# A change to a kernel

A Trainium2 kernel in raw Bass. Each change is traced through the code before it is run; then its result is given, and at the end why.

## The inputs

From the reference program:

~~~python
D_MODEL = 1024
BATCH = 1
SEQ = 256
DEPTH = 2
MEM_LEN = 256
N_BRANCHES = 4
MIX_WIDTH = D_MODEL // N_BRANCHES
HEAD_DIM = 64
MIX_HEADS = MIX_WIDTH // HEAD_DIM
NSA_CMP_LEN = 32
NSA_CMP_STRIDE = 16
NSA_SLC_LEN = 64
NSA_TOP_N = 8
NSA_WINDOW = 512
Q_BLOCK = 128
FORCE_BONUS = 1e4
N_BUCKETS = 32
MAX_DISTANCE = 128
RET_CHUNK = 128
ROPE_BASE = 10000.0
RET_NORM_EPS = 1e-5
RWKV_DECAY_LORA = 32
RWKV_AAA_LORA = 32
RWKV_GATE_LORA = 64
RWKV_GN_EPS = 64e-5
RWKV_SIZES = (MIX_WIDTH, MIX_WIDTH, MIX_WIDTH, RWKV_DECAY_LORA, RWKV_AAA_LORA, RWKV_GATE_LORA)
RWKV_COLS = sum(RWKV_SIZES)
CONV_WIDTH = 3
XA_HEADS = 4
XA_HEAD_DIM = D_MODEL // XA_HEADS
D_FF = 4 * D_MODEL
IN_SIZES = (MIX_WIDTH, 6 * HEAD_DIM, 3 * MIX_HEADS, 4 * MIX_WIDTH, RWKV_COLS, 3 * MIX_WIDTH, N_BRANCHES * D_MODEL)
IN_COLS = sum(IN_SIZES)
RMS_EPS = 1e-6
NEG_INF = -1e30
DEPTH_2 = 1
D_MIX = D_MODEL
SB_HEAD_DIM = 64
D_SB = D_MIX // 2
SB_HEADS = D_SB // SB_HEAD_DIM
BLOCK_Q = 128
LRU_BLOCKS = 4
def setup_inputs(seed=0):
    out = dict(first_inputs(seed))
    for name, value in second_inputs(seed + 1).items():
        if name != "x":
            out[name + "_2"] = value
    return out
def setup_inputs(seed=0):
    import zlib
    import numpy as np
    out = dict(_drawn_inputs(seed))
    spreads = {}
    factors = {'nsa_cmp_pe': 4.692,
     'ret_norm_g': 5.121,
     'rwkv_w2': 3.081,
     'rwkv_a0': 2.768,
     'rwkv_k_k': 5.525,
     'rwkv_k_a': 4.495,
     'rwkv_ln_g': 5.468,
     'rwkv_ln_b': 5.367,
     'ln_xa_pre': 2.763,
     'ln_xa_post': 2.814,
     'ln_mlp_pre': 2.766,
     'ln_mlp_post': 2.922,
     'q_norm_g_2': 8.0,
     'k_norm_g_2': 6.375,
     'lru_conv_b_2': 6.573,
     'lru_wa_2': 2.692,
     'lru_ba_2': 22.869,
     'lru_bx_2': 8.0,
     'conf_dw_b_2': 5.305,
     'conf_ln_g_2': 4.628,
     'conf_ln_b_2': 64.0,
     'conf_pw_b_2': 6.47,
     'norm2_g_2': 4.125}
    for name, (base, spread) in spreads.items():
        noise = np.random.default_rng([zlib.crc32(name.encode()), seed]).standard_normal(out[name].shape)
        drawn = base * np.exp(spread * noise) if base else spread * noise
        out[name] = jnp.asarray(drawn.astype(out[name].dtype))
    for name, factor in factors.items():
        out[name] = (out[name] * factor).astype(out[name].dtype)
    return out
~~~

## The kernel

This version passes the check below. Parts that the changes do not touch are left out, as marked.

~~~python
import math
from contextlib import ExitStack
import numpy as np
import concourse.bass as bass
from concourse import mybir
F32 = mybir.dt.float32
ALU = mybir.AluOpType
ACT = mybir.ActivationFunctionType
AX = mybir.AxisListType
MUL, ADD, SUB, MAX = ALU.mult, ALU.add, ALU.subtract, ALU.max
RING = 4
PIECE = 4096
ARENA = 22300
NEG = -1e30
class Cols:
    def __init__(self, items):
        self.at, self.n = {}, 0
        for name, n in items:
            self.at[name] = (self.n, n)
            self.n += n
SHAPE_COLS = Cols([("ident", 128), ("rev", 128), ("rot", 128), ("bones", 128), ("ones", 128),
                   ("tri_ge", 128), ("s_lt_t", 128), ("s_le_t", 128), ("bdiag", 128),
                   ("cos", 256), ("sin", 256), ("lev", 7 * 128), ("rowf", 2), ("eps6", 1), ("eps5", 1), ("eps64", 1)])
ONCE_COLS = Cols([("causal", 384), ("onehot", 512), ("dec", 4 * 384)])
LAYER_ITEMS = [("g_mix", 8), ("g_xa", 8), ("g_mem", 8), ("g_mlp", 8), ("pe", 32), ("ret_g", 2),
               ("mu", 7), ("w0", 2), ("a0", 2), ("k_k", 2), ("k_a", 2), ("r_k", 2), ("ln_g", 2),
               ("ln_b", 2), ("w2", 256), ("a2", 256), ("g2", 256), ("conv", 6)]
PAR_COLS = Cols([(f"{n}{l}", c) for l in range(2) for n, c in LAYER_ITEMS]
                + [("rel", 4), ("g1", 8), ("g2n", 8), ("qg", 1), ("kg", 1), ("cw", 8), ("cb", 2),
                   ("wa", 256), ("wx", 256), ("ba", 2), ("bx", 2), ("lam", 2), ("dw", 62), ("db", 2),
                   ("lng", 2), ("lnb", 2), ("pw", 512), ("pb", 2), ("og", 8), ("rt", 288)])
def shape_constants():
    c = np.zeros((128, SHAPE_COLS.n), np.float32)
    once = np.zeros((128, ONCE_COLS.n), np.float32)
    def put(name, a):
        arr, cols = (c, SHAPE_COLS) if name in SHAPE_COLS.at else (once, ONCE_COLS)
        o, n = cols.at[name]
        arr[:a.shape[0], o:o + n] = a
    p = np.arange(128)
    eye = np.eye(128, dtype=np.float32)
    put("ident", eye)
    put("rev", eye[::-1])
    rot = np.zeros((128, 128), np.float32)
    for m in range(128):
        d = m % 64
        if d < 32:
            rot[m + 32, m] = -1.0
        else:
            rot[m - 32, m] = 1.0
    put("rot", rot)
    blk = (p[:, None] // 64 == p[None, :] // 64).astype(np.float32)
    put("bones", blk)
    put("bdiag", blk)
    put("ones", np.ones((128, 128), np.float32))
    put("tri_ge", (p[:, None] >= p[None, :]).astype(np.float32))
    put("s_lt_t", (p[:, None] < p[None, :]).astype(np.float32))
    put("s_le_t", (p[:, None] <= p[None, :]).astype(np.float32))
    half = 32
    inv = (np.float32(10000.0) ** (-np.arange(half, dtype=np.float32) / np.float32(half))).astype(np.float32)
    ang = np.arange(256, dtype=np.float32)[:, None] * inv[None, :]
    put("cos", np.cos(ang).astype(np.float32).T[p % 32])
    put("sin", np.sin(ang).astype(np.float32).T[p % 32])
    m = np.arange(384)
    put("causal", np.where(m[None, :] > 128 + p[:, None], np.float32(NEG), np.float32(0)))
    lev = np.zeros((128, 7, 128), np.float32)
    for i in range(7):
        s = 1 << i
        a, b = p[:, None], p[None, :]
        lev[:, i, :] = (a // (2 * s) == b // (2 * s)) & (a % (2 * s) < s) & (b % (2 * s) >= s)
    put("lev", lev.reshape(128, -1))
    dist = np.maximum(255 - np.arange(512), 0)
    nf = np.maximum(dist, 1).astype(np.float32)
    large = 16 + (np.log(nf / np.float32(16)) / np.float32(math.log(8.0)) * np.float32(16)).astype(np.int32)
    bucket = np.where(dist < 16, dist, np.minimum(large, 31))
    put("onehot", (np.arange(32)[:, None] == bucket[None, :]).astype(np.float32))
    put("rowf", np.stack([(p >= 31), np.ones(128)], 1).astype(np.float32))
    dec = np.zeros((128, 4, 384), np.float64)
    for h in range(4):
        lg = math.log(1.0 - 2.0 ** (-5.0 - h))
        for c0, (s0, t0, n) in ((0, (0, 0, 256)), (256, (128, 128, 128))):
            d = (t0 + np.arange(n))[None, :] - (s0 + p)[:, None]
            dec[:, h, c0:c0 + n] = np.where(d >= 0, np.exp(np.maximum(d, 0) * lg) * 0.125, 0.0)
    put("dec", dec.reshape(128, -1).astype(np.float32))
    for nm, v in (("eps6", 1e-6), ("eps5", 1e-5), ("eps64", 64e-5)):
        put(nm, np.full((128, 1), v, np.float32))
    return c, once
def in_columns():
    q = list(range(0, 256))
    kc, vc, ks, vs, kw, vw = [list(range(256 + 64 * i, 320 + 64 * i)) for i in range(6)]
    g = list(range(640, 652))
    r = 652
    w = 1676
    c = 2572
    return [q + kc + vc + ks + ks,
            kw + kw + vs + vw + g,
            list(range(r, r + 512)),
            list(range(r + 768, r + 1024)) + list(range(r + 512, r + 768)),
            list(range(w, w + 512)),
            list(range(w + 512, w + 896)),
            list(range(c, c + 512)),
            list(range(c + 512, c + 768))] + [list(range(3340 + 512 * i, 3852 + 512 * i)) for i in range(8)]
def piece_widths():
    out = []
    for _ in range(2):
        cols = in_columns()
        out += [8 * len(cols[0]), 8 * len(cols[1]), PIECE]
        out += [8 * len(c) for c in cols[2:]]
        out += [PIECE] * 2 + [PIECE] * 2
        out += [PIECE] * 8
        out += [PIECE] * 16
    out += [PIECE] * 5 + [PIECE] * 2 + [PIECE] * 96
    return out
class Stream:
    def __init__(self, key):
        self.key, self.n, self.ops = key, 0, []
    def put(self, fn, deps, inc=True):
        self.ops.append((tuple(d for d in deps if d is not None), fn, inc))
        if inc:
            self.n += 1
        return (self.key, self.n)
    def now(self):
        return (self.key, self.n) if self.n else None
    def play(self, eng, sems):
        seen = {}
        for deps, fn, inc in self.ops:
            need = {}
            for k, v in deps:
                need[k] = max(need.get(k, 0), v)
            for k, v in need.items():
                if seen.get(k, 0) < v:
                    eng.wait_ge(sems[k], v)
                    seen[k] = v
            if fn is None:
                continue
            ins = fn(eng)
            if inc:
                ins.then_inc(sems[self.key], 1)
def build(nc, W, CS, CO, PR, GB, x_in, mem_in, out, scratch, dbg):
    ctx = ExitStack()
    with ctx:
        def sb(name, n):
            return ctx.enter_context(nc.sbuf_tensor(name, [128, n], F32))
        ring = sb("ring", RING * PIECE)
        cst = sb("cst", SHAPE_COLS.n)
        par = sb("par", PAR_COLS.n)
        X = sb("resid", 2048)
        hT = sb("hT", 2048)
        memT = sb("memT", 2048)
        biasM = sb("biasM", 4 * 384)
        arena = sb("arena", ARENA)
        psum = ctx.enter_context(nc.psum_tensor("psum", [128, 8, 512], F32))
        P, A, V, G, S, D = (Stream(k) for k in "PAVGSD")
        sems = {k: ctx.enter_context(nc.semaphore(f"s_{k}")) for k in "PAVGSD"}
        dma_n = {}
        def dma(stream, key, dst, src, deps=()):
            if key not in sems:
                sems[key] = ctx.enter_context(nc.semaphore(f"s_{key}"))
                dma_n[key] = 0
            dma_n[key] += 16
            sem = sems[key]
            stream.put(lambda e: e.dma_start(dst, src).then_inc(sem, 16), deps, inc=False)
            return (key, dma_n[key])
        def C(name):
            o, n = SHAPE_COLS.at[name]
            return cst[:, o:o + n]
        def R(name):
            o, n = PAR_COLS.at[name]
            return par[:, o:o + n]
        def vt(o, a, b, op, *deps):
            return V.put(lambda e: e.tensor_tensor(o, a, b, op), (V.now(), *deps))
        def vs(o, a, s1, s2, op0, op1, *deps):
            if s2 is None:
                return V.put(lambda e: e.tensor_scalar(o, a, s1, None, op0), (V.now(), *deps))
            return V.put(lambda e: e.tensor_scalar(o, a, s1, s2, op0, op1), (V.now(), *deps))
        def vst(o, a, s, b, op0, op1, *deps):
            return V.put(lambda e: e.scalar_tensor_tensor(out=o, in0=a, scalar=s, in1=b, op0=op0, op1=op1),
                         (V.now(), *deps))
        def vc(o, a, *deps):
            return V.put(lambda e: e.tensor_copy(o, a), (V.now(), *deps))
        def vr(o, a, op, *deps):
            return V.put(lambda e: e.tensor_reduce(o, a, AX.X, op), (V.now(), *deps))
        def vrec(o, a, *deps):
            return V.put(lambda e: e.reciprocal(o, a), (V.now(), *deps))
        def vset(o, v, *deps):
            return V.put(lambda e: e.memset(o, v), (V.now(), *deps))
        def act(o, a, f, *deps, bias=0.0, scale=1.0, acc=None):
            if acc is None:
                return A.put(lambda e: e.activation(o, a, f, bias=bias, scale=scale), (A.now(), *deps))
            return A.put(lambda e: e.activation(o, a, f, bias=bias, scale=scale, accum_out=acc), (A.now(), *deps))
        def ac(o, a, *deps):
            return A.put(lambda e: e.activation(o, a, ACT.Copy), (A.now(), *deps))
        def mm(o, pairs, *deps, start=True, stop=True, skip=False):
            n = len(pairs)
            for i, (a, b) in enumerate(pairs):
                tok = P.put(lambda e, a=a, b=b, i=i: e.matmul(o, a, b, start=start and i == 0,
                                                              stop=stop and i == n - 1, skip_group_check=skip),
                            deps if i == 0 else (), inc=i == n - 1)
            return tok
        def tr(o, a, *deps):
            return P.put(lambda e: e.transpose(o, a, C("ident")), deps)
        free = [(i, None) for i in range(8)]
        def bank():
            return free.pop(0)
        def give(b, tok):
            free.append((b, tok))
        widths = piece_widths()
        wr = {"n": 0, "o": 0, "free": [None] * RING, "held": [False] * RING}
        def weight():
            i = wr["n"]
            s = i % RING
            assert not wr["held"][s]
            n = widths[i]
            wr["n"], wr["held"][s] = i + 1, True
            o = wr["o"]
            wr["o"] += 128 * n
            dst = ring[:, s * PIECE:s * PIECE + n]
            src = bass.AP(tensor=W.tensor, offset=o, ap=[[n, 128], [1, n]])
            tok = dma(S, f"w{s}", dst, src, (wr["free"][s],))
            return s, dst, tok
        def done(s, tok):
            wr["held"][s] = False
            wr["free"][s] = tok
        ar = {"n": 0}
        def al(*dims):
            n = int(np.prod(dims))
            o = ar["n"]
            ar["n"] += n
            ar["m"] = max(ar.get("m", 0), ar["n"])
            v = arena[:, o:o + n]
            if len(dims) == 2:
                v = v.rearrange("p (a b) -> p a b", a=dims[0])
            if len(dims) == 3:
                v = v.rearrange("p (a b c) -> p a b c", a=dims[0], b=dims[1])
            return v
        def again(ap, c):
            dims = "p a b -> p (a b)"
            return ap.rearrange(dims)[:, 512 * c:512 * c + 512].rearrange("p (h n) -> p h n", h=4)
        def barrier():
            toks = [q.now() for q in (P, A, V, G)]
            for q in (P, A, V, G, D):
                q.put(None, toks, inc=False)
            ar["n"] = 0
        def dump(name, ap):
            if name in dbg:
                t = dma(D, "dbg", dbg[name], ap, [q.now() for q in (P, A, V, G)])
                for q in (P, A, V, G):
                    q.put(None, (t,), inc=False)
        t_cst = dma(A, "c0", cst[:, :], CS)
        t_par = dma(A, "c1", par[:, :], PR)
        Xv = X[:, :].rearrange("p (t d) -> p t d", t=2)
        t_x = dma(A, "c2", Xv, x_in.rearrange("b (t p) d -> p (b t) d", t=2))
        hTv = hT[:, :].rearrange("p (k t) -> p k t", k=8)
        memTv = memT[:, :].rearrange("p (k t) -> p k t", k=8)
        junk = al(1024)
        mem_s = al(2, 1024)
        t_m = dma(A, "c3", mem_s, mem_in.rearrange("b (t p) d -> p (b t) d", t=2))
        causal, onehot = al(384), al(512)
        t_once = dma(A, "c4", arena[:, ar["n"] - 896:ar["n"]], CO[:, 0:896])
        for q in (P, A, V, G):
            q.put(None, (t_cst, t_par, t_x, t_once), inc=False)
        def rsq(o, a, scale, eps, *deps):
            t = act(o, a, ACT.Sqrt, *deps, bias=C(eps), scale=scale)
            return vrec(o, o, t)
        def norm_T(src, dst, gname, junk, rs, xn):
            for t in range(2):
                a = act(junk, src[:, t, :], ACT.Square, V.now(), acc=rs[:, t:t + 1])
            rsq(rs[:, 2:4], rs[:, 0:2], 1.0 / 1024, "eps6")
            last = None
            for t in range(2):
                v = vs(xn[:, t, :], src[:, t, :], rs[:, 2 + t:3 + t], None, MUL, None)
                for j in range(2):
                    b, r = bank()
                    for k in range(4):
                        p = tr(psum[:, b, 128 * k:128 * k + 128], xn[:, t, 512 * j + 128 * k:512 * j + 128 * k + 128],
                               *((v, r) if k == 0 else ()))
                    pv = psum[:, b, :].rearrange("p (k n) -> p k n", k=4)
                    o = dst[:, 4 * j:4 * j + 4, 128 * t:128 * t + 128]
                    if gname is None:
                        last = ac(o, pv, p)
                    else:
                        last = vt(o, pv, R(gname)[:, 4 * j:4 * j + 4].unsqueeze(2).broadcast_to([128, 4, 128]), MUL, p)
                    give(b, last)
            return last
        def post_add(banks, gb, tgb, toks, rs, tmp):
            for t in range(2):
                for j in range(2):
                    a = act(tmp[:, 0:512], psum[:, banks[t][j], :], ACT.Square, toks[t][j], V.now(),
                            acc=rs[:, 2 * t + j:2 * t + j + 1])
            v = vt(rs[:, 4:6], rs[:, 0:4:2], rs[:, 1:4:2], ADD, a)
            rsq(rs[:, 6:8], rs[:, 4:6], 1.0 / 1024, "eps6", v)
            for t in range(2):
                for j in range(2):
                    v = vst(tmp[:, 512:1024], psum[:, banks[t][j], :], rs[:, 6 + t:7 + t], gb[:, 512 * j:512 * j + 512],
                            MUL, MUL, tgb)
                    give(banks[t][j], v)
                    v = vt(Xv[:, t, 512 * j:512 * j + 512], Xv[:, t, 512 * j:512 * j + 512], tmp[:, 512:1024], ADD)
            return v
        def tok_out(lhs, nk, npieces, *deps):
            banks, toks = [[None] * 2 for _ in range(2)], [[None] * 2 for _ in range(2)]
            for j in range(2):
                s, w, tw = weight()
                wv = w.rearrange("p (k n) -> p k n", k=8)
                for t in range(2):
                    b, r = bank()
                    banks[t][j] = b
                    toks[t][j] = mm(psum[:, b, :], [(lhs[:, k, 128 * t:128 * t + 128], wv[:, k, :]) for k in range(8)],
                                    r, tw, *deps)
                done(s, toks[1][j])
            return banks, toks
        def proj(wv, c0, n, rhs, *deps):
            i = 0
            while i < n:
                m = min(2, n - i)
                b, r = bank()
                for q in range(m):
                    c = c0 + 128 * (i + q)
                    tok = mm(psum[:, b, 256 * q:256 * q + 256], [(wv[:, k, c:c + 128], rhs[:, k, :]) for k in range(8)],
                             r, *deps)
                yield b, i, m, tok
                i += m
        def kview(w, k=8):
            return w.rearrange("p (k n) -> p k n", k=k)
        def half(b, q=None):
            v = psum[:, b, :].rearrange("p (q n) -> p q n", q=2)
            return v if q is None else v[:, q, :]
        def head_stats(src, eps, scale, sqb, rb, *deps):
            v = vt(sqb, src, src, MUL, *deps)
            b, r = bank()
            p = mm(psum[:, b, :], [(C("bones"), sqb.rearrange("p a b -> p (a b)"))], v, r)
            a = act(rb, half(b), ACT.Sqrt, p, V.now(), bias=C(eps), scale=scale)
            give(b, a)
            return vrec(rb, rb, a)
        def head_norm(o, eps, cen, sqb, rb, *deps):
            b, r = bank()
            p = mm(psum[:, b, :], [(C("bones"), o.rearrange("p a b -> p (a b)"))], r, *deps)
            v = vst(cen, half(b), -1.0 / 64, o, MUL, ADD, p)
            give(b, v)
            head_stats(cen, eps, 1.0 / 64, sqb, rb)
            return vt(cen, cen, rb, MUL)
        def gpost(l, i):
            return gbt[:, :], dma(D, "gb", gbt[:, :], GB[l * 3 + i:l * 3 + i + 1, :].broadcast_to([128, 1024]),
                                  (V.now(),))
        gbt = sb("gb", 1024)
        rs0 = al(8)
        V.put(None, (t_m,), inc=False)
        A.put(None, (t_m,), inc=False)
# ... lines 347 to 354 left out
        t2 = dma(D, "hk", hank, bass.AP(tensor=scratch.tensor, offset=0, ap=[[1, 128], [512, 4], [1, 384]]), (t1,))
# ... lines 356 to 362 left out
        for l in range(2):
# ... lines 364 to 418 left out
            VB = al(4, 64)
# ... lines 420 to 676 left out
            M = {}
# ... lines 678 to 899 left out
            def up(g):
                s, w, tw = weight()
                for b, i, m, tok in proj(kview(w), 0, 4, hTv, tw, th):
                    a = act(rl, half(b), ACT.Relu, tok, V.now())
                    give(b, a)
                    v = vt(hh[g % 2][:, i:i + 2, :], rl, rl, MUL, a, tokd[g % 2])
                done(s, tok)
                return v
            def down(g, v):
                s, w, tw = weight()
                wv = kview(w, 4)
                for t in range(2):
                    for j in range(2):
                        b, r = acc[t][j]
                        tok = mm(psum[:, b, :], [(hh[g % 2][:, k, 128 * t:128 * t + 128], wv[:, k, 512 * j:512 * j + 512])
                                                 for k in range(4)], r, tw, v, start=g == 0, stop=g == 7)
                        tl[t][j] = tok
                done(s, tok)
                tokd[g % 2] = tok
# ... lines 919 to 935 left out
        junk, rs, xn = al(1024), al(8), al(2, 1024)
# ... lines 937 to 957 left out
        s, w, tw = weight()
        wv = kview(w)
# ... lines 960 to 967 left out
        s, w, tw = weight()
        for b, i, m, tok in proj(kview(w), 0, 4, hTv, tw):
# ... lines 970 to 972 left out
        s, w, tw = weight()
        cvl, cgt = al(2, 256), al(2, 256)
        for b, i, m, tok in proj(kview(w), 0, 4, hTv, tw):
# ... lines 976 to 1032 left out
        sm = al(2, 8)
        lam = R("lam").unsqueeze(2)
        hbv = al(4)
        vs(hbv[:, 0:2], R("ba"), 0.5, None, MUL, None)
        vs(hbv[:, 2:4], R("bx"), 0.5, None, MUL, None)
        vst(sm[:, :, 0:1], lam, -1.0, lam, MUL, ALU.min)
        act(sm[:, :, 1:2], sm[:, :, 0:1], ACT.Exp, V.now())
        a = act(sm[:, :, 2:3], sm[:, :, 1:2], ACT.Ln, bias=C("ones")[:, 0:1])
        vs(sm[:, :, 3:4], sm[:, :, 1:2], 1.0, None, ADD, None, a)
        vs(sm[:, :, 4:5], sm[:, :, 3:4], -1.0, None, ADD, None)
# ... lines 1043 to 1048 left out
        for nm, dst, o in (("wa", t1, 0), ("wx", t2, 2)):
# ... lines 1050 to 1052 left out
            for j in range(2):
                a = act(dst[:, j, :], half(b, j), ACT.Tanh, tok, vl, scale=0.5, bias=hbv[:, o + j:o + j + 1])
            give(b, a)
        for j in range(2):
            v = vs(t1[:, j, :], t1[:, j, :], 1.0, sm[:, j, 5:6], ADD, MUL, a)
        aL = al(2, 256)
        act(aL, t1, ACT.Exp, v)
        a = act(t3, t1, ACT.Tanh)
        vs(t1, t3, -1.0, None, ADD, None, a)
        vrec(t1, t1)
# ... lines 1063 to 1067 left out
        for j in range(2):
            V.put(lambda e, j=j: e.tensor_tensor_scan(hL[:, j, :], aL[:, j, :], t2[:, j, :], 0.0, MUL, ADD), (V.now(),))
        c0 = math.sqrt(2.0 / math.pi)
        vt(t1, xg, xg, MUL)
        vs(t1, t1, 0.044715, 1.0, MUL, ADD)
        v = vt(t1, t1, xg, MUL)
        a = act(t3, t1, ACT.Tanh, v, scale=c0)
        vst(t3, t3, 1.0, xg, ADD, MUL, a)
        vst(yc[1], t3, 0.5, hL, MUL, MUL)
        dump("y_b", yc[1].rearrange("p a b -> p (a b)"))
        cu = al(2, 256)
        for j in range(2):
# ... lines 1080 to 1082 left out
        b, r = bank()
        p = mm(psum[:, b, 0:256], [(C("ones"), cu[:, j, :]) for j in range(2)], r, v)
        v = vst(cu, psum[:, b, 0:256].unsqueeze(1).broadcast_to([128, 2, 256]), -1.0 / 256, cu, MUL, ADD, p)
        give(b, v)
        v = vt(t1, cu, cu, MUL)
        b, r = bank()
        p = mm(psum[:, b, 0:256], [(C("ones"), t1[:, j, :]) for j in range(2)], r, v)
        a = act(t2[:, 0, :], psum[:, b, 0:256], ACT.Sqrt, p, bias=C("eps6"), scale=1.0 / 256)
        give(b, a)
        vrec(t2[:, 0, :], t2[:, 0, :], a)
        vt(cu, cu, t2[:, 0:1, :].broadcast_to([128, 2, 256]), MUL)
        for j in range(2):
            v = vs(cu[:, j, :], cu[:, j, :], R("lng")[:, j:j + 1], R("lnb")[:, j:j + 1], MUL, ADD)
        a = act(t1, cu, ACT.Tanh, v, scale=0.5)
        vst(t1, t1, 1.0, cu, ADD, MUL, a)
        v = vs(t1, t1, 0.5, None, MUL, None)
# ... lines 1099 to 1104 left out
        give(b, v)
        dump("y_c", yc[2].rearrange("p a b -> p (a b)"))
        sqa = al(4, 256)
        for i, n in enumerate((4, 2, 2)):
            v = vt(sqa[:, 0:n, :], yc[i], yc[i], MUL)
            b, r = bank()
            p = mm(psum[:, b, 0:256], [(C("ones"), sqa[:, j, :]) for j in range(n)], r, v)
            a = act(t2[:, 0, :], psum[:, b, 0:256], ACT.Sqrt, p, bias=C("eps6"), scale=1.0 / (128 * n))
            give(b, a)
            vrec(t2[:, 0, :], t2[:, 0, :], a)
            vt(yc[i], yc[i], t2[:, 0:1, :].broadcast_to([128, n, 256]), MUL)
            for j in range(n):
                q = (0, 4, 6)[i] + j
                v = vs(hTv[:, q, :], yc[i][:, j, :], R("og")[:, q:q + 1], None, MUL, None)
        banks, toks = tok_out(hTv, 8, 2, v)
        for t in range(2):
            for j in range(2):
                xs = Xv[:, t, 512 * j:512 * j + 512]
                v = vt(xs, xs, psum[:, banks[t][j], :], ADD, toks[t][j])
                give(banks[t][j], v)
        dump("x_mid", X[:, :])
        barrier()
        junk, rs, xn = al(1024), al(8), al(2, 1024)
        th = norm_T(Xv, hTv, "g2n", junk, rs, xn)
        lg, oh, l3, s4, gw = al(2, 36), al(2, 4), al(2, 32), al(2, 16), al(2, 32)
        oh1 = al(2, 32)
        rt = R("rt").rearrange("p (k n) -> p k n", k=8)
        b, r = bank()
        for t in range(2):
            tok = mm(psum[:, b, 64 * t:64 * t + 36], [(hTv[:, k, 128 * t:128 * t + 128], rt[:, k, :]) for k in range(8)],
                     r, th)
        a = ac(lg, psum[:, b, 0:128].rearrange("p (t n) -> p t n", t=2)[:, :, 0:36], tok)
        give(b, a)
        def col(i):
            return s4[:, :, i:i + 1]
        vr(col(0), lg[:, :, 0:4], MAX, a)
        vt(oh, lg[:, :, 0:4], col(0).broadcast_to([128, 2, 4]), ALU.is_equal)
        v = vt(lg[:, :, 0:4], lg[:, :, 0:4], col(0).broadcast_to([128, 2, 4]), SUB)
        a = act(lg[:, :, 0:4], lg[:, :, 0:4], ACT.Exp, v)
        vr(col(1), lg[:, :, 0:4], ADD, a)
        vrec(col(1), col(1))
        vs(oh, oh, -1.0, 1e30, ADD, MUL)
        for t in range(2):
            vt(l3[:, t, :].rearrange("p (g e) -> p g e", g=4), lg[:, t, 4:36].rearrange("p (g e) -> p g e", g=4),
               oh[:, t, :].unsqueeze(2).broadcast_to([128, 4, 8]), ADD)
        vr(col(2), l3, MAX)
        vt(oh1, l3, col(2).broadcast_to([128, 2, 32]), ALU.is_equal)
        vst(l3, oh1, -2e30, l3, MUL, ADD)
        vr(col(3), l3, MAX)
        vt(gw, l3, col(3).broadcast_to([128, 2, 32]), ALU.is_equal)
        v = vt(col(4), col(3), col(2), SUB)
        a = act(col(4), col(4), ACT.Exp, v)
        vs(col(5), col(4), 1.0, None, ADD, None, a)
        vrec(col(5), col(5))
        vst(col(5), col(5), 0.5, col(1), MUL, MUL)
        vt(col(6), col(5), col(4), MUL)
        vt(gw, gw, col(6).broadcast_to([128, 2, 32]), MUL)
        vt(oh1, oh1, col(5).broadcast_to([128, 2, 32]), MUL)
        v = vt(gw, gw, oh1, ADD)
        dump("gw", gw.rearrange("p a b -> p (a b)"))
        th_ = [al(4, 256) for _ in range(2)]
        sg = al(2, 256)
        tokd = [None, None]
        def expert_in(e):
            sg_, wg, tg_ = weight()
            su, wu, tu = weight()
            hb_ = th_[e % 2]
            for i in (0, 2):
                b1, r1 = bank()
                for q in range(2):
                    c = 128 * (i + q)
                    tok1 = mm(half(b1, q), [(kview(wg)[:, k, c:c + 128], hTv[:, k, :]) for k in range(8)], r1, tg_)
                b2, r2 = bank()
                for q in range(2):
                    c = 128 * (i + q)
                    tok2 = mm(half(b2, q), [(kview(wu)[:, k, c:c + 128], hTv[:, k, :]) for k in range(8)], r2, tu)
                a = act(sg, half(b1), ACT.Tanh, tok1, V.now(), scale=0.5)
                v = vst(sg, sg, 1.0, half(b1), ADD, MUL, a)
                give(b1, v)
                v = vt(hb_[:, i:i + 2, :], sg, half(b2), MUL, tok2, tokd[e % 2])
                give(b2, v)
            done(sg_, tok1)
            done(su, tok2)
            return v
        def expert_out(e, v):
            s, w, tw = weight()
            wv = kview(w, 4)
            for t in range(2):
                for j in range(2):
                    b, r = bank()
                    tok = mm(psum[:, b, :], [(th_[e % 2][:, k, 128 * t:128 * t + 128], wv[:, k, 512 * j:512 * j + 512])
                                             for k in range(4)], r, tw, v)
                    xs = Xv[:, t, 512 * j:512 * j + 512]
                    vv = vst(xs, psum[:, b, :], gw[:, t, e:e + 1], xs, MUL, ADD, tok)
                    give(b, vv)
            done(s, tok)
            tokd[e % 2] = tok
            return vv
        vp = expert_in(0)
        for e in range(32):
            vn = expert_in(e + 1) if e < 31 else None
            vl_ = expert_out(e, vp)
            vp = vn
        t_out = dma(A, "out", out.rearrange("b (t p) d -> p (b t) d", t=2), Xv, (vl_,))
        A.put(None, (t_out,), inc=False)
        D.put(None, [(k, dma_n[k]) for k in ("hk", "gb", "dbg") if k in dma_n], inc=False)
        print("arena", ar["m"])
        assert wr["n"] == len(widths), (wr["n"], len(widths))
        print("instructions", {q.key: (len(q.ops), q.n) for q in (P, A, V, G, S, D)})
        block = ctx.enter_context(nc.Block())
        @block.sync
        def _(eng):
            S.play(eng, sems)
        @block.gpsimd
        def _(eng):
            D.play(eng, sems)
        @block.scalar
        def _(eng):
            A.play(eng, sems)
        @block.tensor
        def _(eng):
            P.play(eng, sems)
        @block.vector
        def _(eng):
            V.play(eng, sems)
def tiles(v, n):
    return np.asarray(v).reshape(n, 128).T
def pack_params(i):
    c = np.zeros((128, PAR_COLS.n), np.float32)
    def put(name, a, r0=0):
        o, n = PAR_COLS.at[name]
        a = np.asarray(a)
        c[r0:r0 + a.shape[0], o:o + n] = a.reshape(a.shape[0], -1)
    for l in range(2):
        for nm, src in (("g_mix", "ln_mix_pre"), ("g_xa", "ln_xa_pre"), ("g_mem", "ln_mem"), ("g_mlp", "ln_mlp_pre")):
            put(f"{nm}{l}", tiles(i[src][l], 8))
        pe = i["nsa_cmp_pe"][l].T
        put(f"pe{l}", np.concatenate([pe, pe], 0))
        put(f"mu{l}", tiles(i["rwkv_mu"][l], 7))
        for nm, src in (("ret_g", "ret_norm_g"), ("w0", "rwkv_w0"), ("a0", "rwkv_a0"), ("k_k", "rwkv_k_k"),
                        ("k_a", "rwkv_k_a"), ("r_k", "rwkv_r_k"), ("ln_g", "rwkv_ln_g"), ("ln_b", "rwkv_ln_b")):
            put(f"{nm}{l}", tiles(i[src][l], 2))
        put(f"w2{l}", i["rwkv_w2"][l], 0)
        put(f"a2{l}", i["rwkv_a2"][l], 32)
        put(f"g2{l}", i["rwkv_g2"][l], 64)
        put(f"conv{l}", i["conv_w"][l].reshape(3, 2, 128).transpose(2, 0, 1))
    put("rel", i["rel_bias"])
    put("g1", tiles(i["norm1_g_2"][0], 8))
    put("g2n", tiles(i["norm2_g_2"][0], 8))
    put("qg", np.concatenate([i["q_norm_g_2"][0]] * 2)[:, None])
    put("kg", np.concatenate([i["k_norm_g_2"][0]] * 2)[:, None])
    put("cw", i["lru_conv_w_2"][0].reshape(4, 2, 128).transpose(2, 0, 1))
    put("cb", tiles(i["lru_conv_b_2"][0], 2))
    for nm, src in (("wa", "lru_wa_2"), ("wx", "lru_wx_2")):
        a = np.zeros((128, 2, 128), np.float32)
        for b in range(4):
            e = 64 * (b % 2)
            a[e:e + 64, b // 2, e:e + 64] = i[src][0, b]
        put(nm, a)
    put("ba", tiles(i["lru_ba_2"][0], 2))
    put("bx", tiles(i["lru_bx_2"][0], 2))
    put("lam", tiles(i["lru_lambda_2"][0], 2))
    put("dw", i["conf_dw_w_2"][0].reshape(31, 2, 128).transpose(2, 0, 1))
    put("db", tiles(i["conf_dw_b_2"][0], 2))
    put("lng", tiles(i["conf_ln_g_2"][0], 2))
    put("lnb", tiles(i["conf_ln_b_2"][0], 2))
    put("pw", i["conf_pw_w_2"][0].reshape(2, 128, 256).transpose(1, 0, 2))
    put("pb", tiles(i["conf_pw_b_2"][0], 2))
    put("og", tiles(i["out_norm_g_2"][0], 8))
    rt = np.concatenate([i["router_coarse_2"][0], i["router_fine_2"][0]], 1)
    put("rt", rt.reshape(8, 128, 36).transpose(1, 0, 2))
    return c
def pack_weights(i):
    parts = []
    def piece(w, k):
        w = np.asarray(w)
        parts.append(np.ascontiguousarray(w.reshape(k, 128, -1).transpose(1, 0, 2)).reshape(-1))
    def halves(w, n):
        for j in range(n):
            piece(w[:, 512 * j:512 * j + 512], 8)
    for l in range(2):
# ... lines 1286 to 1288 left out
        piece(w[:, cols[1]], 8)
        c = np.zeros((128, 32, 128), np.float32)
        ck = i["nsa_cmp_w"][l, 0].transpose(1, 0, 2)
        c[0:64, :, 0:64] = ck
        c[0:64, :, 64:128] = ck
        c[64:128, :, 0:64] = i["nsa_cmp_w"][l, 1].transpose(1, 0, 2)
        parts.append(c.reshape(-1))
        for cc in cols[2:]:
            piece(w[:, cc], 8)
        for m in (0, 2):
            parts.append(np.ascontiguousarray(i["w_branch"][l, m:m + 2].reshape(2, 2, 128, 1024)
                                              .transpose(2, 0, 1, 3)).reshape(-1))
        halves(i["w_mix_out"][l], 2)
# ... lines 1302 to 1305 left out
        def mu(g):
            piece(w1[:, 512 * g:512 * g + 512], 8)
        mu(0)
        for g in range(8):
            if g < 7:
                mu(g + 1)
            piece(w2[512 * g:512 * g + 512, :], 4)
    halves(i["w_in_2"][0], 5)
    halves(i["w_out_2"][0], 2)
    def ei(e):
        piece(i["exp_w_gate_2"][0, e], 8)
        piece(i["exp_w_up_2"][0, e], 8)
    ei(0)
    for e in range(32):
        if e < 31:
            ei(e + 1)
        piece(i["exp_w_down_2"][0, e], 4)
    return np.concatenate(parts)
DEBUG = {"biasM":1536,"hT":2048,"kcmp":15,"o_nsa":512,"o_ret":512,"y_rwkv":512,"o_rwkv":512,"o_conv":512,"x_mix":2048,"x_xa":2048,"x_l0":2048,"x_first":2048,"y_a":1024,"y_b":512,"y_c":512,"x_mid":2048,"gw":64}
def kernel(**inputs):
    import concourse.bacc as _bacc
    from concourse.bass_utils import run_bass_kernel_spmd as _run
    i = {k: np.asarray(v) for k, v in inputs.items()}
    cs, co = shape_constants()
    arrays = {"W": pack_weights(i), "CS": cs, "CO": co, "PR": pack_params(i),
              "GB": np.stack([i[n][l] for l in range(2) for n in ("ln_mix_post", "ln_xa_post", "ln_mlp_post")]),
              "x": i["x"], "mem": i["mem"]}
    nc = _bacc.Bacc("TRN2", target_bir_lowering=False, num_devices=1)
    aps = {k: nc.dram_tensor(k, v.shape, F32, kind="ExternalInput").ap() for k, v in arrays.items()}
    out = nc.dram_tensor("out", (1, 256, 1024), F32, kind="ExternalOutput").ap()
    scratch = nc.dram_tensor("scratch", (4, 512), F32, kind="Internal").ap()
    dbg = {k: nc.dram_tensor(f"dbg_{k}", (128, n), F32, kind="ExternalOutput").ap() for k, n in DEBUG.items()}
    build(nc, aps["W"], aps["CS"], aps["CO"], aps["PR"], aps["GB"], aps["x"], aps["mem"], out, scratch, dbg)
    r = _run(nc, [arrays], core_ids=[0])
    return r.results[0]["out"]
~~~

## The check

Each version is built for the chip and then run in the instruction-level simulator with its race detector on. The run must end, and the outputs must be finite and agree with the reference within bounds. A version can fail by a data race, a semaphore race, a deadlock, NaN or inf, wrong values, a read of memory that it has not written, or a refusal by the build. The simulator fills memory that was never written with NaN and refuses most reads of bytes that still belong to an earlier tile.

## Change 1, to the kernel above

~~~diff
--- before.py
+++ after.py
@@ -10,8 +10,9 @@
 MUL, ADD, SUB, MAX = ALU.mult, ALU.add, ALU.subtract, ALU.max
 RING = 4
 PIECE = 4096
-ARENA = 22300
+ARENA = 21900
 NEG = -1e30
+CAP = 64
 class Cols:
     def __init__(self, items):
         self.at, self.n = {}, 0
@@ -19,7 +20,7 @@
             self.at[name] = (self.n, n)
             self.n += n
 SHAPE_COLS = Cols([("ident", 128), ("rev", 128), ("rot", 128), ("bones", 128), ("ones", 128),
-                   ("tri_ge", 128), ("s_lt_t", 128), ("s_le_t", 128), ("bdiag", 128),
+                   ("tri_ge", 128), ("iota", 64), ("s_lt_t", 128), ("s_le_t", 128), ("bdiag", 128),
                    ("cos", 256), ("sin", 256), ("lev", 7 * 128), ("rowf", 2), ("eps6", 1), ("eps5", 1), ("eps64", 1)])
 ONCE_COLS = Cols([("causal", 384), ("onehot", 512), ("dec", 4 * 384)])
 LAYER_ITEMS = [("g_mix", 8), ("g_xa", 8), ("g_mem", 8), ("g_mlp", 8), ("pe", 32), ("ret_g", 2),
@@ -53,6 +54,7 @@
     put("bdiag", blk)
     put("ones", np.ones((128, 128), np.float32))
     put("tri_ge", (p[:, None] >= p[None, :]).astype(np.float32))
+    put("iota", np.tile(np.arange(CAP, dtype=np.float32), (128, 1)))
     put("s_lt_t", (p[:, None] < p[None, :]).astype(np.float32))
     put("s_le_t", (p[:, None] <= p[None, :]).astype(np.float32))
     half = 32
@@ -120,9 +122,17 @@
         return (self.key, self.n)
     def now(self):
         return (self.key, self.n) if self.n else None
-    def play(self, eng, sems):
+    def play(self, eng, sems, flag, flag_token):
         seen = {}
-        for deps, fn, inc in self.ops:
+        self.run(eng, sems, self.ops, seen)
+        eng.wait_ge(sems[flag_token[0]], flag_token[1])
+        v = eng.value_load(flag, min_val=0, max_val=1)
+        with eng.If(v == 0):
+            self.run(eng, sems, self.paths[0], dict(seen))
+        with eng.Else():
+            self.run(eng, sems, self.paths[1], dict(seen))
+    def run(self, eng, sems, ops, seen):
+        for deps, fn, inc in ops:
             need = {}
             for k, v in deps:
                 need[k] = max(need.get(k, 0), v)
@@ -156,7 +166,7 @@
             if key not in sems:
                 sems[key] = ctx.enter_context(nc.semaphore(f"s_{key}"))
                 dma_n[key] = 0
-            dma_n[key] += 16
+            dma_n[key] = dma_n.get(key, 0) + 16
             sem = sems[key]
             stream.put(lambda e: e.dma_start(dst, src).then_inc(sem, 16), deps, inc=False)
             return (key, dma_n[key])
@@ -205,7 +215,13 @@
             free.append((b, tok))
         widths = piece_widths()
         wr = {"n": 0, "o": 0, "free": [None] * RING, "held": [False] * RING}
+        early = []
+        def preload(n):
+            for _ in range(n):
+                early.append(fetch())
         def weight():
+            return early.pop(0) if early else fetch()
+        def fetch():
             i = wr["n"]
             s = i % RING
             assert not wr["held"][s]
@@ -1127,7 +1143,7 @@
         junk, rs, xn = al(1024), al(8), al(2, 1024)
         th = norm_T(Xv, hTv, "g2n", junk, rs, xn)
         lg, oh, l3, s4, gw = al(2, 36), al(2, 4), al(2, 32), al(2, 16), al(2, 32)
-        oh1 = al(2, 32)
+        oh1, mk_, posm, flg = al(2, 32), al(2, 32), al(2, 32), al(4)
         rt = R("rt").rearrange("p (k n) -> p k n", k=8)
         b, r = bank()
         for t in range(2):
@@ -1154,14 +1170,169 @@
         vt(gw, l3, col(3).broadcast_to([128, 2, 32]), ALU.is_equal)
         v = vt(col(4), col(3), col(2), SUB)
         a = act(col(4), col(4), ACT.Exp, v)
-        vs(col(5), col(4), 1.0, None, ADD, None, a)
+        vt(mk_, oh1, gw, ADD, a)
+        vs(col(5), col(4), 1.0, None, ADD, None)
         vrec(col(5), col(5))
         vst(col(5), col(5), 0.5, col(1), MUL, MUL)
         vt(col(6), col(5), col(4), MUL)
         vt(gw, gw, col(6).broadcast_to([128, 2, 32]), MUL)
         vt(oh1, oh1, col(5).broadcast_to([128, 2, 32]), MUL)
-        v = vt(gw, gw, oh1, ADD)
+        vt(gw, gw, oh1, ADD)
         dump("gw", gw.rearrange("p a b -> p (a b)"))
+        b, r = bank()
+        mm(psum[:, b, 0:32], [(C("s_lt_t"), mk_[:, 0, :])], r, V.now())
+        mm(psum[:, b, 32:64], [(C("ones"), mk_[:, 0, :]), (C("s_lt_t"), mk_[:, 1, :])])
+        tok = mm(psum[:, b, 64:96], [(C("ones"), mk_[:, 0, :]), (C("ones"), mk_[:, 1, :])])
+        v = vr(flg[:, 0:1], psum[:, b, 64:96], MAX, tok)
+        flag = flg[:, 1:2].bitcast(mybir.dt.int32)
+        t_flag = vs(flag, flg[:, 0:1], CAP + 0.5, None, ALU.is_gt, None)
+        vt(posm, psum[:, b, 0:64].rearrange("p (t n) -> p t n", t=2), mk_, MUL)
+        v = vt(posm, posm, mk_, ADD)
+        give(b, v)
+        vs(posm, posm, -1.0, None, ADD, None)
+        preload(RING)
+        dump("posm", posm.rearrange("p a b -> p (a b)"))
+        dump("hT2", hT[:, :])
+        keep = ({q: q.n for q in (P, A, V, G, S, D)}, list(free), dict(wr), list(wr["free"]), list(wr["held"]),
+                dict(dma_n), ar["n"], list(early))
+        common = {q: q.ops for q in (P, A, V, G, S, D)}
+        def begin():
+            for q in (P, A, V, G, S, D):
+                q.n, q.ops = keep[0][q], []
+            free[:] = keep[1]
+            wr.update(keep[2])
+            wr["free"], wr["held"] = list(keep[3]), list(keep[4])
+            dma_n.clear()
+            dma_n.update(keep[5])
+            ar["n"] = keep[6]
+            early[:] = keep[7]
+        def finish(tok, after):
+            for q in (P, A, V, G):
+                q.put(None, (tok,) if q is A else (), inc=False)
+            t_out = dma(A, "out", out.rearrange("b (t p) d -> p (b t) d", t=2), Xv, (tok,))
+            A.put(None, (t_out,), inc=False)
+            D.put(None, [(k, dma_n[k]) for k in ("hk", "gb", "dec", "dbg") if k in dma_n], inc=False)
+            assert wr["n"] == len(widths), (wr["n"], len(widths))
+            for q in (P, A, V, G, S, D):
+                q.paths.append(q.ops)
+        for q in (P, A, V, G, S, D):
+            q.paths = []
+        begin()
+        acc = [[bank() for _ in range(2)] for _ in range(2)]
+        tacc = [[None] * 2 for _ in range(2)]
+        OH = [al(2, 128) for _ in range(2)]
+        OG = [al(2, 128) for _ in range(2)]
+        XE = [al(8, 128) for _ in range(2)]
+        aT = [al(4, CAP) for _ in range(2)]
+        sgm = al(4 * CAP)
+        YT = [al(8, 128) for _ in range(2)]
+        YE = [al(1024) for _ in range(2)]
+        SE = [al(2, 128) for _ in range(2)]
+        tx, ty, t_read, t_at = {}, {}, {}, {}
+        def gather(p):
+            i = p % 2
+            for t in range(2):
+                for e in range(2):
+                    x_ = posm[:, t, 2 * p + e:2 * p + e + 1]
+                    v = vs(OH[i][:, t, CAP * e:CAP * e + CAP], C("iota"), x_, None, ALU.is_equal, None,
+                           t_read.get(("oh", p - 2)))
+                    g = gw[:, t, 2 * p + e:2 * p + e + 1]
+                    vg_ = vs(OG[i][:, t, CAP * e:CAP * e + CAP], OH[i][:, t, CAP * e:CAP * e + CAP], g, None, MUL, None,
+                             t_read.get(("og", p - 2)))
+            for j in range(2):
+                b, r = bank()
+                for k in range(4):
+                    c = 512 * j + 128 * k
+                    tok = mm(psum[:, b, 128 * k:128 * k + 128], [(xn[:, t, c:c + 128], OH[i][:, t, :]) for t in range(2)],
+                             r, v)
+                v2 = vt(XE[i][:, 4 * j:4 * j + 4, :], psum[:, b, :].rearrange("p (k n) -> p k n", k=4),
+                        R("g2n")[:, 4 * j:4 * j + 4].unsqueeze(2).broadcast_to([128, 4, 128]), MUL, tok,
+                        t_read.get(("x", p - 2)))
+                give(b, v2)
+            t_read["oh", p] = tok
+            tx[p] = v2
+            b, r = bank()
+            for t in range(2):
+                tok = tr(psum[:, b, 128 * t:128 * t + 128], OG[i][:, t, :], r, vg_)
+            t_read["og", p] = tok
+            a = ac(SE[i], psum[:, b, 0:256].rearrange("p (t n) -> p t n", t=2), tok, t_read.get(("s", p - 2)))
+            give(b, a)
+            t_at["s", p] = a
+            if p == 0:
+                dump("oh0", OH[0].rearrange("p a b -> p (a b)"))
+                dump("xe0", XE[0].rearrange("p a b -> p (a b)"))
+                dump("se0", SE[0].rearrange("p a b -> p (a b)"))
+        def gate_up(e):
+            p, i = e // 2, e % 2
+            sg_, wg, tg_ = weight()
+            su, wu, tu = weight()
+            xs = XE[p % 2][:, :, CAP * i:CAP * i + CAP]
+            b, r = bank()
+            for q, w_, tw_ in ((0, wg, tg_), (1, wu, tu)):
+                for c in range(4):
+                    tok = mm(psum[:, b, 256 * q + CAP * c:256 * q + CAP * c + CAP],
+                             [(kview(w_)[:, k, 128 * c:128 * c + 128], xs[:, k, :]) for k in range(8)], r, tw_, tx[p])
+                if q == 0:
+                    done(sg_, tok)
+            done(su, tok)
+            if i:
+                t_read["x", p] = tok
+            a = act(sgm, half(b, 0), ACT.Tanh, tok, V.now(), scale=0.5)
+            v = vst(sgm, sgm, 1.0, half(b, 0), ADD, MUL, a)
+            v = vt(aT[i].rearrange("p a b -> p (a b)"), sgm, half(b, 1), MUL, t_read.get(("a", e - 2)))
+            give(b, v)
+            t_at["a", e] = v
+            if e == 0:
+                dump("aT0", aT[0].rearrange("p a b -> p (a b)"))
+        def down_(e):
+            p, i = e // 2, e % 2
+            s, w, tw = weight()
+            wv = kview(w, 4)
+            b, r = bank()
+            for c in range(8):
+                tok = mm(psum[:, b, CAP * c:CAP * c + CAP], [(wv[:, k, 128 * c:128 * c + 128], aT[i][:, k, :]) for k in range(4)],
+                         r, tw, t_at["a", e])
+            done(s, tok)
+            t_read["a", e] = tok
+            a = ac(YT[p % 2][:, :, CAP * i:CAP * i + CAP], psum[:, b, :].rearrange("p (k n) -> p k n", k=8), tok,
+                   t_read.get(("y", p - 2)))
+            give(b, a)
+            t_at["y", p] = a
+        def scatter(p):
+            i = p % 2
+            for j in range(2):
+                b, r = bank()
+                for k in range(4):
+                    tok = tr(psum[:, b, 128 * k:128 * k + 128], YT[i][:, 4 * j + k, :], r, t_at["y", p])
+                a = ac(YE[i][:, 512 * j:512 * j + 512], psum[:, b, :], tok, t_read.get(("s", p - 2)))
+                give(b, a)
+            t_read["y", p] = tok
+            for j in range(2):
+                for t in range(2):
+                    b, r = acc[t][j]
+                    tok = mm(psum[:, b, :], [(SE[i][:, t, :], YE[i][:, 512 * j:512 * j + 512])], r, a, t_at["s", p],
+                             start=p == 0, stop=p == 15)
+                    tacc[t][j] = tok
+            t_read["s", p] = tok
+            if p == 0:
+                dump("ye0", YE[0])
+        gather(0)
+        gate_up(0)
+        for e in range(32):
+            if e % 2 == 0 and e < 30:
+                gather(e // 2 + 1)
+            if e < 31:
+                gate_up(e + 1)
+            if e % 2 == 0 and e:
+                scatter(e // 2 - 1)
+            down_(e)
+        scatter(15)
+        for t in range(2):
+            for j in range(2):
+                xs = Xv[:, t, 512 * j:512 * j + 512]
+                v = vt(xs, xs, psum[:, acc[t][j][0], :], ADD, tacc[t][j])
+        finish(v, None)
+        begin()
         th_ = [al(4, 256) for _ in range(2)]
         sg = al(2, 256)
         tokd = [None, None]
@@ -1205,28 +1376,26 @@
             vn = expert_in(e + 1) if e < 31 else None
             vl_ = expert_out(e, vp)
             vp = vn
-        t_out = dma(A, "out", out.rearrange("b (t p) d -> p (b t) d", t=2), Xv, (vl_,))
-        A.put(None, (t_out,), inc=False)
-        D.put(None, [(k, dma_n[k]) for k in ("hk", "gb", "dbg") if k in dma_n], inc=False)
-        print("arena", ar["m"])
-        assert wr["n"] == len(widths), (wr["n"], len(widths))
-        print("instructions", {q.key: (len(q.ops), q.n) for q in (P, A, V, G, S, D)})
+        finish(vl_, None)
+        for q in (P, A, V, G, S, D):
+            q.ops = common[q]
+        print("instructions", {q.key: (len(q.ops), [len(x) for x in q.paths]) for q in (P, A, V, G, S, D)}, ar["m"])
         block = ctx.enter_context(nc.Block())
         @block.sync
         def _(eng):
-            S.play(eng, sems)
+            S.play(eng, sems, flag[0:1, :], t_flag)
         @block.gpsimd
         def _(eng):
-            D.play(eng, sems)
+            D.play(eng, sems, flag[0:1, :], t_flag)
         @block.scalar
         def _(eng):
-            A.play(eng, sems)
+            A.play(eng, sems, flag[0:1, :], t_flag)
         @block.tensor
         def _(eng):
-            P.play(eng, sems)
+            P.play(eng, sems, flag[0:1, :], t_flag)
         @block.vector
         def _(eng):
-            V.play(eng, sems)
+            V.play(eng, sems, flag[0:1, :], t_flag)
 def tiles(v, n):
     return np.asarray(v).reshape(n, 128).T
 def pack_params(i):
@@ -1321,7 +1490,7 @@
             ei(e + 1)
         piece(i["exp_w_down_2"][0, e], 4)
     return np.concatenate(parts)
-DEBUG = {"biasM":1536,"hT":2048,"kcmp":15,"o_nsa":512,"o_ret":512,"y_rwkv":512,"o_rwkv":512,"o_conv":512,"x_mix":2048,"x_xa":2048,"x_l0":2048,"x_first":2048,"y_a":1024,"y_b":512,"y_c":512,"x_mid":2048,"gw":64}
+DEBUG = {"x_mid":2048,"gw":64,"posm":64,"oh0":256,"xe0":1024,"hT2":2048,"se0":256,"ye0":1024,"aT0":256}
 def kernel(**inputs):
     import concourse.bacc as _bacc
     from concourse.bass_utils import run_bass_kernel_spmd as _run
~~~

### Trace

1. The hunks in order.
- `ARENA` goes 22300 to 21900; `CAP = 64`.
- A constant `iota`, 64 columns, joins `SHAPE_COLS` and `shape_constants`.
- `Stream.play` is split into common ops, a wait on the flag token, a `value_load`, and an If/Else over `paths[0]` and `paths[1]`.
- `dma_n` uses `get`.
- `weight` becomes `early` plus `fetch`, with `preload`.
- `mk_`, `posm`, `flg` are allocated, and `mk_` is formed before `gw` and `oh1` are scaled.
- Position counting uses one PSUM bank; then come the flag, `preload(RING)`, two dumps and a snapshot.
- Path 0 is new: `gather`, `gate_up`, `down_`, `scatter`, with double buffers OH, OG, XE, aT, YT, YE, SE.
- Path 1 is the old expert loop. `finish` closes each path.
- `DEBUG` is shortened.

2. Space. Columns before: ring 16384, cst 2565, par 3150, X/hT/memT 6144, biasM 1536, gb 1024, arena 22300, in all 53103, or 212412 bytes. After: 53103 + 64 - 400 = 52767, or 211068 bytes, under the limit of about 208 KiB. Path 0 in the arena: 3516 words through `flg`, then 512+512+2048+512+256+2048+2048+512 = 8448, in all 11964. The earlier peak lies in lines left out, so whether it stays under 21900 cannot be formed.

3. Constants. `C("iota")` is `cst[:, o:o+64]`, filled by `put("iota", ...)` with 0..63 on 128 partitions. The single CS load covers it and `t_cst` is waited for at the start. Written before read.

4. Positions. Does `mk_` see unscaled one-hots? `vt(mk_, oh1, gw, ADD, a)` precedes both multiplies, so yes. `s_lt_t` as stationary gives out[t] = the sum over s<t; the second half adds the ones product of half 0. The three groups share one bank, but each has ended before the next start clears bits, so the has_written rule in the Trainium skill's PSUM page does no harm. `posm = pos*mk + mk - 1` gives the position, or -1 for an unselected expert. Columns 64:96 hold totals; the flag is total > 64.5. The bank is released on the V token of `posm`, after `vr` and the product. Sound.

5. Branching. Every engine waits for `t_flag` before `value_load`, and V wrote those bytes. Whether each engine's `value_load` and `If` build is not shown. Tokens: `begin` restores `q.n`, `free`, `dma_n`, `wr` and fresh list copies of `free`/`held`, so both paths count from the same values. "out" is in `sems` but absent from `dma_n` on path 1, and `get(key, 0)` covers that.

6. Weight ring. `preload(4)` fetches gate0, up0, gate1, up1. Path 0 consumes gate_up(0), gate_up(1), down_(0), gate_up(2), down_(1), which is the order of `pack_weights`. After both gate_ups all four slots are released, so the held assert passes and each DMA waits for its P token. At e=31 only `down_` remains, so the total matches `len(widths)`. No cycle appears.

7. PSUM. `acc` takes four banks and four remain. `gate_up` fills 512 columns with eight closed groups; ACT reads after `tok`, V after ACT, and the bank is given back on V's token. The accumulation groups of `scatter` have a bank each, open from p=0 to p=15. V reads them after `tacc`. Nothing collides.

8. Double buffers, each against its reader's token.
- XE: `gather(2)` at e=2 asks for `("x", 0)`, set by `gate_up(1)` at e=0. Present.
- OH and OG: tokens are set inside `gather` itself. Present.
- aT: `gate_up(e+1)` asks for `("a", e-1)`, set by `down_(e-1)` one trip earlier. Present.
- YT: `down_(4)` asks for `("y", 0)`, set by `scatter(0)` at e=2. Present.
- YE: `scatter(2)` asks for `("s", 0)`, set by `scatter(0)`. Present.

9. SE: is `("s", p-2)` set when `gather(p)` asks? The trips run as follows. Before the loop: gather(0), writing SE[0]. e=0: gather(1), writing SE[1], gate_up(1), down_(0). e=1: gate_up(2), down_(1). e=2: **gather(2)**, gate_up(3), then **scatter(0)**, down_(2). `gather(2)` has i=0 and runs `ac(SE[i], ..., t_read.get(("s", p - 2)))`; key ("s", 0) is stored only at the end of `scatter(0)`, later in the same trip. `get` returns None and no wait is made. SE[0] then receives pair 2's matrix before `scatter(0)` has been issued.

10. Which value does `scatter(0)` read: the old one, the new one, or either? Its matmuls wait for `a`, the YE copy on A. That copy is put after the SE[0] overwrite on A, and `ac` also waits for `A.now()`. So the overwrite has completed when the matmul reads. The `t_at["s", 0]` token is older and is satisfied too. On every schedule `scatter(0)` multiplies pair 0's rows by pair 2's matrix: ordered, hence not a race.

11. Middle and last trips. e=6: gather(4) overwrites SE[0] before scatter(2). The overwrite waits for P transposes that follow scatter(0)'s matmuls, and PE matmuls complete in program order as the Trainium skill's TensorE page states, so no race arises there either. e=28: gather(15) overwrites SE[1] before scatter(13). At e=30 no gather runs, so scatter(14) and scatter(15) use the right matrices. Pairs 0 to 13 out of 16 are scattered with the gates and tokens of pairs 2 to 15. Slots, weights and YE are all finite, so the sums stay finite.

12. Does path 0 run? With 256 tokens, two experts each, the mean count is 16 per expert; exceeding 64 would need strong skew, in which case path 1, unharmed, would run. The input data cannot settle this on the page, but path 0 is the likely one.

13. Weighing. The certain fault on path 0 is the missing SE wait, which resolves to a fixed overwrite before the read. No deadlock or NaN precedes it. Builder support for `value_load` and the unseen arena peak are lesser doubts. The forecast is a finite output far from the reference.

Verdict before the run: it gives wrong values (chance of passing: 7 in 100).

### Result

The version failed with a semaphore race.

~~~text
SemaphoreRace: Activation (I-2014) waits for semaphore $118 s_dbg >= 48, which can be met by Pool (I-715) (incremented it to 48) and also by Pool (I-716) (incremented it to 64): on hardware the wait may pass after either.
~~~

## Trying a fix

Activation (I-2014) waits for `s_dbg` >= 48, the third dump's count: `x_mid` 16, `gw` 32, `posm` 48. Pool I-715 brings it to 48; Pool I-716, the `hT2` dump, brings it to 64. The change put these dumps back to back. Waits without an increment leave `q.now()` unchanged, so `hT2` depends on nothing after `posm`'s DMA or Activation's wait, and either completion can fill the count. `oh0`, `xe0` and `se0` have the same slip. A repair must order each dump after the previous one's full count; inside `dump` it covers every pair, also across `begin`, which restores `dma_n`. Separately, steps 9 to 11 found that `gather` overwrites `SE` before `scatter` reads it; putting `scatter` first in the trip stores the `("s", p - 2)` token in time.

~~~diff
--- before.py
+++ after.py
@@ -259,5 +259,6 @@
         def dump(name, ap):
             if name in dbg:
-                t = dma(D, "dbg", dbg[name], ap, [q.now() for q in (P, A, V, G)])
+                prev = ("dbg", dma_n["dbg"]) if "dbg" in dma_n else None
+                t = dma(D, "dbg", dbg[name], ap, [q.now() for q in (P, A, V, G)] + [prev])
                 for q in (P, A, V, G):
                     q.put(None, (t,), inc=False)
@@ -1320,10 +1321,10 @@
         gate_up(0)
         for e in range(32):
+            if e % 2 == 0 and e:
+                scatter(e // 2 - 1)
             if e % 2 == 0 and e < 30:
                 gather(e // 2 + 1)
             if e < 31:
                 gate_up(e + 1)
-            if e % 2 == 0 and e:
-                scatter(e // 2 - 1)
             down_(e)
         scatter(15)
~~~

Each dump's DMA now starts after the earlier dump count is complete, so no later increment can stand in for a counted one. `scatter(0)` at e=2 needs only `down_(0)` and `down_(1)`, both already issued, and the weight order and arena use stay the same, so no cycle or space cost arises. The remaining doubt is the branch and path 0, whose later part the race may have hidden. A pass is likely. Chance of passing: 79 in 100.

The patched version passed the check.

The pass confirms the two hunks together; neither was run alone, nor was the version run on a chip. The chained wait on D cures the race at all adjacent dumps and gives up their overlap. The "must" in "A repair must order each dump after the previous one's full count" is too strong: an order behind every wait for that count would also be safe. The reordering puts the matmuls and the `SE` copy of `gather(p)` behind `scatter(p - 2)`; a third `SE` buffer, with its token taken from `("s", p - 3)`, would have allowed the old order. "needs only `down_(0)` and `down_(1)`" is false: `scatter(0)` also needs `SE[0]`, from `gather(0)`.

## Why change 1 failed

The rule is the Trainium skill's DMA page's: with two DMAs in flight on one semaphore, partial completions of the later can fill the earlier count. An increment that a wait did not count is safe when ordered after that wait or after the increments it counted. Before the change, work queued behind each printed dump's wait gave that order, as between `x_mid` and `gw`.

For `SE` the rule is that the next write of a buffer must be ordered behind the last read of its old contents; a token looked up before it is stored gives no wait.

On a chip this pair looks harmless: each queue's wait for 48 is followed directly by its wait for 64, which means both landed. That rests on the code; not run.

The trace in hindsight. No step tested the dumps. Step 1 listed "two dumps and a snapshot", and steps 4 and 5 passed them by; of the DMA semaphores step 5 looked by name only at "out". The unstated assumption was that `dump`, unchanged, stays safe wherever it is called. Writing down the `dbg` values and the `q.now()` lists at the two adjacent calls would have shown the second DMA ordered neither behind the waits for the first count nor behind the increments they count.

Step 13 ranked the SE fault first because "No deadlock or NaN precedes it", without asking about semaphores met before path 0. Steps 9 to 11 hold against the code. That the SE fault alone gives wrong values was not run. The patched version lacks it, since `scatter(e // 2 - 1)` now precedes `gather(e // 2 + 1)`.

To carry over. When a change adds calls to a helper whose DMAs share one semaphore, check that each new DMA is ordered behind every wait for the previous count, or behind the increments that those waits count; if the helper adds no dependency on the previous count, two calls with no work between them can have the same dependencies and be in flight together.
